# Start-up of the first superblock: how the input gain reaches SBUF, order of the Vector engine's work on the first x tiles, and pacing of the weight splits

A Trainium2 kernel in Tile, reviewed for correctness before it was run.

## The reference

~~~python
import functools
import jax, jax.numpy as jnp
from jax import lax
import numpy as np
D_MODEL = 1024
BATCH = 1
SEQ = 2048
DEPTH = 1
DEC_BATCH = 1
DEC_SEQ = 64
PAST_LEN = 512
CHUNK = 64
LEFT_CHUNKS = 8
WINDOW_ROWS = LEFT_CHUNKS * CHUNK
BAND = (LEFT_CHUNKS + 1) * CHUNK
D_MIX = D_MODEL
W_A = D_MIX // 2
H_A = 8
DH_A = W_A // H_A
W_B = D_MIX - W_A
H_B = 4
DK_B = W_B // H_B
DV_B = W_B // H_B
REL_CLIP = 128
GLA_BLOCK = 16
EPS = 1e-6
ATTN_SCALE = DH_A ** -0.5
NEG_INF = -1e30
N_IN = 4 * W_A + 4 * W_B
SPLITS = [W_A, 2 * W_A, 3 * W_A, 4 * W_A, 4 * W_A + W_B, 4 * W_A + 2 * W_B, 4 * W_A + 3 * W_B]
kernel_name = 'hymba_chunkattn_hgrn2_stream_step'
def rms_norm(x, g):
    xf = x.astype(jnp.float32)
    y = xf * lax.rsqrt(jnp.mean(xf * xf, axis=-1, keepdims=True) + EPS)
    return (y * g.astype(jnp.float32)).astype(x.dtype)
def band_attention(q, k, v, rel, valid, rel_bias):
    idx = jnp.clip(rel, -REL_CLIP, REL_CLIP) + REL_CLIP
    bias = rel_bias[:, idx].astype(jnp.float32)
    s = jnp.einsum('bnqhd,bnkhd->bnhqk', q, k).astype(jnp.float32) * ATTN_SCALE + bias
    s = jnp.where(valid[None, :, None], s, NEG_INF)
    p = jax.nn.softmax(s, axis=-1).astype(v.dtype)
    return jnp.einsum('bnhqk,bnkhd->bnqhd', p, v)
def prompt_attention(q, k, v, rel_bias):
    B, T, H, Dh = q.shape
    nc = T // CHUNK
    pad = ((0, 0), (WINDOW_ROWS, 0), (0, 0), (0, 0))
    kc = jnp.pad(k, pad).reshape(B, nc + LEFT_CHUNKS, CHUNK, H, Dh)
    vc = jnp.pad(v, pad).reshape(B, nc + LEFT_CHUNKS, CHUNK, H, Dh)
    kb = jnp.concatenate([kc[:, j:j + nc] for j in range(LEFT_CHUNKS + 1)], axis=2)
    vb = jnp.concatenate([vc[:, j:j + nc] for j in range(LEFT_CHUNKS + 1)], axis=2)
    qc = q.reshape(B, nc, CHUNK, H, Dh)
    band = jnp.arange(BAND)
    rel = jnp.arange(CHUNK)[:, None] + WINDOW_ROWS - band[None, :]
    key_chunk = jnp.arange(nc)[:, None] - LEFT_CHUNKS + (band // CHUNK)[None, :]
    valid = (key_chunk >= 0)[:, None, :]
    return band_attention(qc, kb, vb, rel, valid, rel_bias).reshape(B, T, H, Dh)
def sample_attention(q, k, v, ck, cv, rel_bias):
    B, T, H, Dh = q.shape
    R = ck.shape[1]
    kk = jnp.concatenate([ck, k], axis=1)[:, None]
    vv = jnp.concatenate([cv, v], axis=1)[:, None]
    qpos = PAST_LEN + jnp.arange(T)
    kpos = jnp.concatenate([PAST_LEN - R + jnp.arange(R), qpos])
    rel = qpos[:, None] - kpos[None, :]
    qch = qpos // CHUNK
    kch = kpos // CHUNK
    valid = ((kch[None, :] >= qch[:, None] - LEFT_CHUNKS) & (kch[None, :] <= qch[:, None])
             & (kpos[None, :] >= 0))[None]
    return band_attention(q[:, None], kk, vv, rel, valid, rel_bias)[:, 0]
def gla_recurrence(q, k, v, logf, s0):
    B, T, H, DK = q.shape
    DV = v.shape[-1]
    f32 = jnp.float32
    q, k, v, logf = (a.astype(f32) for a in (q, k, v, logf))
    pad = (-T) % GLA_BLOCK
    if pad:
        pw = ((0, 0), (0, pad), (0, 0), (0, 0))
        q, k, v, logf = (jnp.pad(a, pw) for a in (q, k, v, logf))
    nb = (T + pad) // GLA_BLOCK
    def blocks(a):
        return a.reshape(B, nb, GLA_BLOCK, H, a.shape[-1]).swapaxes(0, 1)
    mask = jnp.tril(jnp.ones((GLA_BLOCK, GLA_BLOCK), dtype=bool))
    def step(S, inp):
        qb, kb, vb, gb = inp
        b = jnp.cumsum(gb, axis=1)
        qt = qb * jnp.exp(b)
        kt = kb * jnp.exp(-b)
        A = jnp.where(mask, jnp.einsum('bthk,bshk->bhts', qt, kt), 0.0)
        o = jnp.einsum('bthk,bhkv->bthv', qt, S) + jnp.einsum('bhts,bshv->bthv', A, vb)
        bl = b[:, -1]
        S = jnp.exp(bl)[..., None] * S + jnp.einsum('bshk,bshv->bhkv', kb * jnp.exp(bl[:, None] - b), vb)
        return S, o
    S, o = lax.scan(step, s0.astype(f32), (blocks(q), blocks(k), blocks(v), blocks(logf)))
    o = o.swapaxes(0, 1).reshape(B, nb * GLA_BLOCK, H, DV)[:, :T]
    return o, S.astype(s0.dtype)
def hgrn2_branch(hq, hf, hi, hg, lb, norm_g, s0):
    B, T, _ = hq.shape
    f = lb + (1.0 - lb) * jax.nn.sigmoid(hf.astype(jnp.float32))
    logf = jnp.log(f)
    kk = 1.0 - f
    q = jax.nn.silu(hq)
    heads = lambda a: a.reshape(B, T, H_B, a.shape[-1] // H_B)
    o, S = gla_recurrence(heads(q), heads(kk), heads(hi), heads(logf), s0)
    o = rms_norm(o.astype(hq.dtype), norm_g).reshape(B, T, W_B)
    return o * jax.nn.silu(hg), S
def mixer_layer(x, ln_g, w_in, lb, norm_g, w_out, attn_fn, s0):
    B, T, _ = x.shape
    aq, ak, av, ag, hq, hf, hi, hg = jnp.split(rms_norm(x, ln_g) @ w_in, SPLITS, axis=-1)
    heads = lambda a: a.reshape(B, T, H_A, DH_A)
    k = heads(ak)
    v = heads(av)
    o_a = attn_fn(heads(aq), k, v).reshape(B, T, W_A) * jax.nn.silu(ag)
    o_b, S = hgrn2_branch(hq, hf, hi, hg, lb, norm_g, s0)
    y = x + jnp.concatenate([o_a, o_b], axis=-1) @ w_out
    return y, k, v, S
def setup_inputs(seed: int = 0) -> dict:
    key = jax.random.key(seed)
    ks = jax.random.split(key, 12)
    f32 = jnp.float32
    R = min(WINDOW_ROWS, PAST_LEN)
    return {
        'x_prompt': jax.random.normal(ks[0], (BATCH, SEQ, D_MODEL), f32),
        'x_sample': jax.random.normal(ks[1], (DEC_BATCH, DEC_SEQ, D_MODEL), f32),
        'cache_attn_k': jax.random.normal(ks[2], (DEPTH, DEC_BATCH, R, H_A, DH_A), f32),
        'cache_attn_v': jax.random.normal(ks[3], (DEPTH, DEC_BATCH, R, H_A, DH_A), f32),
        'state_hgrn': 0.5 * jax.random.normal(ks[4], (DEPTH, DEC_BATCH, H_B, DK_B, DV_B), f32),
        'ln_in_g': 1.0 + 0.02 * jax.random.normal(ks[5], (DEPTH, D_MODEL), f32),
        'w_in': jax.random.normal(ks[6], (DEPTH, D_MODEL, N_IN), f32) * D_MODEL ** -0.5,
        'rel_bias': 0.1 * jax.random.normal(ks[7], (DEPTH, H_A, 2 * REL_CLIP + 1), f32),
        'lb_gamma': 0.1 * jax.random.normal(ks[8], (DEPTH + 1, W_B), f32),
        'hg_norm_g': 1.0 + 0.02 * jax.random.normal(ks[9], (DEPTH, H_B, DV_B), f32),
        'w_out': jax.random.normal(ks[10], (DEPTH, D_MIX, D_MODEL), f32) * D_MIX ** -0.5,
        'ln_f_g': 1.0 + 0.02 * jax.random.normal(ks[11], (D_MODEL,), f32),
    }
def reference(x_prompt, x_sample, cache_attn_k, cache_attn_v, state_hgrn, ln_in_g, w_in,
              rel_bias, lb_gamma, hg_norm_g, w_out, ln_f_g):
    lb_all = jnp.cumsum(jax.nn.softmax(lb_gamma.astype(jnp.float32), axis=0), axis=0)
    hp, hs = x_prompt, x_sample
    B, T, _ = x_prompt.shape
    prompt_rows = min(WINDOW_ROWS, T)
    s0_prompt = jnp.zeros((B, H_B, DK_B, DV_B), x_prompt.dtype)
    kp_l, vp_l, sp_l, ks_l, vs_l, ss_l = [], [], [], [], [], []
    for l in range(DEPTH):
        attn_p = functools.partial(prompt_attention, rel_bias=rel_bias[l])
        attn_s = functools.partial(sample_attention, ck=cache_attn_k[l], cv=cache_attn_v[l],
                                   rel_bias=rel_bias[l])
        hp, kp, vp, sp = mixer_layer(hp, ln_in_g[l], w_in[l], lb_all[l], hg_norm_g[l], w_out[l],
                                     attn_p, s0_prompt)
        hs, kd, vd, sd = mixer_layer(hs, ln_in_g[l], w_in[l], lb_all[l], hg_norm_g[l], w_out[l],
                                     attn_s, state_hgrn[l])
        kp_l.append(kp[:, T - prompt_rows:])
        vp_l.append(vp[:, T - prompt_rows:])
        sp_l.append(sp)
        ks_l.append(kd)
        vs_l.append(vd)
        ss_l.append(sd)
    y_prompt = rms_norm(hp, ln_f_g)
    y_sample = rms_norm(hs, ln_f_g)
    new_k_prompt = jnp.stack(kp_l)
    new_v_prompt = jnp.stack(vp_l)
    new_hgrn_prompt = jnp.stack(sp_l)
    new_k_sample = jnp.stack(ks_l)
    new_v_sample = jnp.stack(vs_l)
    new_hgrn_sample = jnp.stack(ss_l)
    return (y_prompt, y_sample, new_k_prompt, new_v_prompt, new_hgrn_prompt,
            new_k_sample, new_v_sample, new_hgrn_sample)
_drawn_inputs = setup_inputs
def setup_inputs(seed=0):
    import zlib
    import numpy as np
    out = dict(_drawn_inputs(seed))
    spreads = {}
    factors = {'cache_attn_k': 2.909, 'rel_bias': 8.0, 'hg_norm_g': 7.435, 'ln_f_g': 2.821}
    for name, (base, spread) in spreads.items():
        noise = np.random.default_rng([zlib.crc32(name.encode()), seed]).standard_normal(out[name].shape)
        drawn = base * np.exp(spread * noise) if base else spread * noise
        out[name] = __import__('jax').numpy.asarray(drawn.astype(out[name].dtype))
    for name, factor in factors.items():
        out[name] = (out[name] * factor).astype(out[name].dtype)
    return out
~~~

## The kernel before

This version passed the check below.

Parts that the change does not touch are left out, as marked.

~~~python
from contextlib import ExitStack
import concourse.bass as bass
import concourse.tile as tile
from concourse import mybir
from concourse.masks import make_identity
from concourse._compat import with_exitstack
F32 = mybir.dt.float32
F32R = mybir.dt.float32r
U32 = mybir.dt.uint32
AF = mybir.ActivationFunctionType
ALU = mybir.AluOpType
ENG = mybir.EngineType
PSUM = bass.MemoryType.PSUM
DRAM = bass.MemoryType.DRAM
P = 128
D = 1024
KT = D // P
SEQ = 2048
DEC = 64
WIN = 512
NPAIR = 4
NHB = 4
EPS = 1e-6
WBUFS = 4
RAWB = 2
XNB = 3
PRB = 4
VTB = 3
BIG = 1e30
NEVER = 1e30
QUEUE = 800.0
SUPER = [
# ... lines 33 to 37 left out
NMAX = 576
JOBS = [[(k, g) for g in range(4) for k in ("hf", "hq", "hi", "hg", "pg", "pq", "pk", "pv")] for _ in SUPER]
JOBS[-1][-12:] = [("hf", 3), ("hq", 3), ("pv", 2), ("pq", 2), ("pk", 2), ("hi", 3), ("hg", 3), ("pg", 2), ("pv", 3),
                  ("pq", 3), ("pk", 3), ("pg", 3)]
class Plan:
    def __init__(self):
# ... lines 44 to 47 left out
        self.stuck = 0
    def spawn(self, gen, prio=1):
        self.count += 1
        th = [prio, self.count, gen, None]
# ... lines 52 to 54 left out
    def _ready(self, want):
        if want is None:
            return True
        if callable(want):
            return want()
        return self._when(want) <= self.now
    def _when(self, want):
        if isinstance(want, tuple):
# ... lines 63 to 66 left out
    def pump(self):
        moved = True
        any_ = False
        while moved:
            moved = False
            for th in list(self.threads):
                while self._ready(th[3]):
                    moved = any_ = True
                    try:
                        th[3] = next(th[2])
                        if th[3] is None:
                            th[3] = self.now + 1.0
                    except StopIteration:
                        self.threads.remove(th)
                        break
                if moved:
                    break
        return any_
    def skip(self):
        times = [self._when(th[3]) for th in self.threads if th[3] is not None and not callable(th[3])]
        times = [t for t in times if t < NEVER]
        self.stuck = 0 if times else self.stuck + 1
        assert self.stuck < 1000, "no thread can go on"
        self.now = max(self.now, min(times)) if times else self.now + 100.0
    def main(self, gen):
        for want in gen:
            self.pump()
            while not self._ready(want):
                if not self.pump() and not self._ready(want):
                    if not callable(want):
                        times = [self._when(th[3]) for th in self.threads if th[3] is not None and not callable(th[3])]
                        self.now = min(times + [self._when(want)])
                    else:
                        self.skip()
    def drain(self):
        while self.threads:
            if not self.pump():
                self.skip()
    def mm(self, n, slow=False):
        self.now += 10.0 + 1.66 * n if slow else 12.0 + n / 2.37
    def pe(self):
        return self.now + 400.0
    def _on(self, e, ns, t):
        start = max(self.now, self.free[e], t)
        self.free[e] = start + ns
        return start + ns + 150.0
# ... lines 113 to 118 left out
    def dma(self, kbytes, t=0.0):
        start = max(self.now, self.free["S"], t)
        self.free["S"] = start + kbytes * 2.8
        return self.free["S"] + 3500.0
class Tok:
# ... lines 124 to 127 left out
    def n(self):
        return sum(t <= self.plan.now for t in self.at)
    def when(self):
        return min(self.at) if self.at else NEVER
    def take(self):
        self.at.remove(min(self.at))
    def get(self):
        while not self.n:
            yield self
        self.take()
    def put(self, k=1, t=0.0):
        self.at += [t] * k
@with_exitstack
def hymba_step(
# ... lines 142 to 147 left out
    state_in,
    ln_in_g,
    w_in,
    rel_rev,
# ... lines 152 to 163 left out
):
# ... lines 165 to 172 left out
    cst = ctx.enter_context(tc.tile_pool(name="cst", bufs=1))
    wk = ctx.enter_context(tc.tile_pool(name="wk", bufs=2))
    dr = ctx.enter_context(tc.tile_pool(name="dr", bufs=1, space=DRAM))
    ps = ctx.enter_context(tc.tile_pool(name="ps", bufs=2, space=PSUM))
    C = Plan()
    uid = [0]
    def T(pool_, shape, dt, tag, **kw):
        uid[0] += 1
        return pool_.tile(list(shape), dt, tag=tag, name=f"{tag}_{uid[0]}", **kw)
    def psum(tag, shape=(P, 512), bufs=1):
        return T(ps, shape, F32, tag, bufs=bufs)
    def acc_ps():
        return psum("acc", bufs=2)
    def s_ps():
        return psum("s", (P, 2, 512))
    def tr_ps():
# ... lines 189 to 196 left out
    def transpose(out, x, idn):
        pe.transpose(out, x, idn)
        C.now += 110.0
    tk = {k: Tok(C, n) for k, n in dict(acc=2, s_ps=1, tr=2, pv=1, g=1, pr=PRB, ph=2, sig=2, vT=VTB, mixa=2,
                                     w=WBUFS, raw=RAWB, xn=XNB, kv0=1, kv1=1, rec=1, sga=2, bias0=1, bias1=1, gf=1, gi=1, gg=1,
                                     ck=1, slot=4, x4=0, x5=0).items()}
    ident = T(cst, [P, P], F32, "ident")
    make_identity(nc, ident)
    ones = T(cst, [P, P], F32R, "ones")
    mask = T(cst, [P, P], U32, "mask")
    eps_t = T(cst, [P, 1], F32, "eps")
# ... lines 208 to 214 left out
    st_p = [None] * NHB
    have = set()
    def constants():
        pool.memset(eps_t, EPS)
        pool.memset(one_t, 1.0)
        maskf = asb[:, 0]
        pool.memset(maskf, 1.0)
        dve.tensor_copy(ones, maskf)
        pool.affine_select(out=maskf, in_=maskf, pattern=[[1, P]], compare_op=ALU.is_ge, fill=0.0,
                           base=0, channel_multiplier=-1)
        dve.tensor_copy(mask, maskf)
        pool.memset(reset, 1.0)
        pool.memset(reset.rearrange("p (b t) -> p b t", t=32)[:, :, 0:1], 0.0)
        pool.memset(asb, 0.0)
    def forget_bounds():
        lmx = T(cst, [P, NHB], F32, "lmx")
        le = T(cst, [P, 2, NHB], F32, "le")
        dve.tensor_tensor(lmx, lbg[:, 0], lbg[:, 1], ALU.max)
        for i in range(2):
            dve.tensor_sub(le[:, i], lbg[:, i], lmx)
        t = C.dve(300)
        yield lambda: "r1" in have
        act.activation(le, le, AF.Exp)
        t = C.act(8, t)
        yield lambda: "s1" in have
        dve.tensor_add(lmx, le[:, 0], le[:, 1])
        dve.reciprocal(lmx, lmx)
        dve.tensor_mul(lb, le[:, 0], lmx)
        dve.tensor_scalar(oml, lb, -1.0, 1.0, ALU.mult, ALU.add)
        C.dve(400, t)
        have.add("bounds")
    mixd = [T(dr, [8, P, b[1]], F32, f"mixd{i}") for i, b in enumerate(SUPER)]
    carry = [[T(dr, [P, 4, 512], F32, f"carry{s}_{p}") for p in range(NPAIR)] for s in range(len(SUPER) - 1)]
    biasd = [T(dr, [P, 2, 640], F32, f"biasd{p}") for p in range(NPAIR)]
    wd = [T(dr, [P, 2, KT, P], F32, f"wd{nt}") for nt in range(32)]
    wod = [T(dr, [P, 2, 4, 512], F32, f"wod{i}") for i in range(7)]
    pa = ctx.enter_context(tc.tile_pool(name="pa", bufs=1))
    px = ctx.enter_context(tc.tile_pool(name="px", bufs=1))
    stkG = ExitStack()
    pg = stkG.enter_context(tc.tile_pool(name="pg", bufs=1, side="right"))
    g_in = T(px, [P, D], F32, "gin")
    xh = T(px, [P, KT, NMAX], F32R, "xh")
    xl = T(px, [P, KT, NMAX], F32R, "xl")
    def w_pair():
        return T(px, [P, 2, KT, P], F32R, "w", bufs=WBUFS)
    def raw_tile():
        return T(px, [P, KT, P], F32, "wraw", bufs=RAWB)
    def rstd_of(ss, rows, n):
        r = T(wk, [P, 1], F32, "rstd", bufs=4)
        act.activation(r[:rows], ss[:rows], AF.Ln, bias=eps_t[:rows], scale=1.0 / n)
        act.activation(r[:rows], r[:rows], AF.Exp, scale=-0.5)
        return r
    def x_rows(sb, c, rows):
        if c < WIN:
            tok = SUPER[sb][0] + c
            return x_prompt[tok : tok + rows, :]
        return x_sample[:rows, :]
    x_there = {}
    x_left = {(-1, 0): True, (-1, 1): True}
    def x_tile(sb, half, c, here=None, gain=None):
        off, bn = SUPER[sb][3][half]
        rows = min(P, off + bn - c)
        if here is None:
            yield from tk["xn"].get()
            xn = T(px, [P, D], F32, "xn", bufs=XNB)
            sp.dma_start(xn[:rows], x_rows(sb, c, rows))
            t = C.dma(512)
        else:
            xn, t = here
        if half and not sb:
            yield lambda: x_there.get((0, 0, 0), (0, 0))[0] == 4
        yield "A", t
        yield from tk["ck"].get()
        junk = T(wk, [P, D], mybir.dt.bfloat16, "ck", bufs=1)
        ss = T(wk, [P, 1], F32, "ss", bufs=4)
        act.activation(junk[:rows], xn[:rows], AF.Square, accum_out=ss[:rows])
        r = rstd_of(ss, rows, D)
        tk["ck"].put()
        t = C.act(1700, t)
        have.add(f"r{c // P}")
        if not sb:
            yield lambda: "gain" in have and (not half or x_there.get((0, 0, 1), (0, 0))[0] == 4)
        g = g_in[:rows] if gain is None else gain
        cut = (slice(0, 512), slice(512, D)) if not sb else (slice(0, D),)
        ends = []
        for k0 in (0, 4):
            if k0 == 0 or not sb:
                c_ = cut[k0 // 4]
                yield "D", t
                dve.scalar_tensor_tensor(xn[:rows, c_], xn[:rows, c_], r[:rows], g[:, c_], ALU.mult, ALU.mult)
                t = C.dve(c_.stop - c_.start + 20, t)
                if k0:
                    have.add(f"s{c // P}")
            yield lambda: x_left.get((sb - 1, half), False)
            yield t
            tags = ("g", "tr") if sb else ("tr", "pv", "g")
            while not any(tk[x].n for x in tags):
                some = [tk[x].when() for x in tags]
                yield min(some) if min(some) < NEVER else C.now + 150.0
            tag = [x for x in tags if tk[x].n][0]
            tk[tag].take()
            pt = psum(tag, bufs={"g": 1, "pv": 1}.get(tag, 2))
            for kt in range(k0, k0 + 4):
                transpose(pt[:, (kt - k0) * P : (kt - k0) * P + rows], xn[:rows, kt * P : (kt + 1) * P],
                          ident[:rows, :rows])
            ends.append((k0, tag, pt, C.pe()))
            if k0 and here is None:
                tk["xn"].put(1, C.pe())
            C.spawn(x_split(sb, half, c, rows, *ends[-1]), 0 if sb or half else -1)
    def x_split(sb, half, c, rows, k0, tag, pt, t):
        yield "A", t
        src = pt.rearrange("p (j t) -> p j t", t=P)[:, :, :rows]
        dh = xh[:, k0 : k0 + 4, c : c + rows]
        dl = xl[:, k0 : k0 + 4, c : c + rows]
        act.copy(dh, src)
        t = C.act(512, t)
        there(sb, half, k0, 0, t)
        yield "D", t
        dve.tensor_sub(dl, src, f32(dh))
        t = C.dve(512, t)
        tk[tag].put(1, t)
        there(sb, half, k0, 1, t)
    def there(sb, half, k0, part, t):
        for key in ((sb, half, part), (sb, half, part, k0)):
            n, last = x_there.get(key, (0, 0.0))
            x_there[key] = (n + 1, max(last, t))
    def x_ready(sb, half, part, k0):
        tiles = (SUPER[sb][3][half][1] + P - 1) // P
        n, t = x_there.get((sb, half, part, k0), (0, 0.0))
        return n == tiles and t <= C.now
    order = []
    feature = dict(hf=20, hq=16, hi=24, hg=28, pg=12, pq=0, pk=4, pv=8)
    for sb, jobs in enumerate(JOBS):
        order += [(sb, feature[k] + g) for k, g in jobs]
    w_at = {}
    raws = {}
    def weights():
        for j, (sb, nt) in enumerate(order):
            if sb:
                yield lambda: j - 1 in w_at
                yield from tk["w"].get()
                w = w_pair()
                sp.dma_start(f32(w), wd[nt])
                t = C.dma(1024)
                w_at[j] = (w, t, t)
                continue
            if j in raws:
                raw, t, tok = raws.pop(j)
            else:
                yield from tk["raw"].get()
                raw = raw_tile()
                sp.dma_start(raw, w_in[nt].rearrange("p (k n) -> p k n", k=KT))
                t, tok = C.dma(512), "raw"
            C.spawn(w_split(j, nt, raw, t, tok), 2)
    def w_split(j, nt, raw, t, tok):
        yield "P", t
        yield lambda: j == 0 or j - 1 in w_at
        yield from tk["w"].get()
        w = w_pair()
        if j < 3:
            pool.tensor_copy(w[:, 0], raw)
            t = C.pool(700, t)
        else:
            dve.tensor_copy(w[:, 0], raw)
            t = C.dve(540, t)
        th = t
        yield "P", t
        for k in range(0, KT, 2):
            pool.tensor_sub(w[:, 1, k : k + 2], raw[:, k : k + 2], f32(w[:, 0, k : k + 2]))
            t = C.pool(320, t)
            if k == 0:
                w_at[j] = (w, th, t + 2500.0)
            if k < KT - 2:
                yield "P", t - 300.0
        if tok:
            tk[tok].put()
        yield t
        sp.dma_start(wd[nt], f32(w))
        C.dma(1024)
    def out_weights():
        for a in range(4):
            for tag in ("raw", "raw", "xn", "xn"):
                yield from tk[tag].get()
            r0, r1 = (raw_tile().rearrange("p k n -> p (k n)") for _ in range(2))
            stage = [T(px, [P, D], F32, "xn", bufs=XNB) for _ in range(2)]
            sp.dma_start(r0, w_out[a * P : (a + 1) * P, :])
            sp.dma_start(r1, w_out[(a + 4) * P : (a + 5) * P, :])
            yield "A", C.dma(1024)
            b11, b12, b21, b22 = r0[:, :512], r0[:, 512:], r1[:, :512], r1[:, 512:]
            state = dict(n=0, t=C.now)
            cols = [slice(c, c + 256) for c in (0, 256)]
            def split(i, src):
                st = stage[state["n"] % 2]
                t = max(state["t"], state.get(state["n"] - 2, 0.0))
                state["n"] += 1
                for c in cols:
                    yield "A", t
                    act.copy(f32r(st[:, c]), src[:, c])
                    t = C.act(256, t)
                    yield "P", t
# ... lines 415 to 430 left out
            yield from split(4, t3)
            tk["ck"].put(1, state["t"])
            yield from minus(b12, b12, b11)
            yield from minus(b22, b22, b12)
            yield from minus(b21, b21, b22)
            for i, src in ((3, b12), (2, b22), (6, b21)):
                yield from split(i, src)
            for tag, n in (("raw", 2), ("xn", 2)):
                tk[tag].put(n, C.now + 4000.0)
            yield C.now + 6000.0
    def project(j, ranges, evac, close=True, ready=None):
        yield lambda: j in w_at
        w, th, tl = w_at[j]
        yield th
        if ready:
            yield lambda: ready(0, 0)
        for off, bn in ranges:
            yield from tk["acc"].get()
            acc = acc_ps()
            n = 0
            for i, (wi, x) in enumerate(((0, xh), (0, xl), (1, xh))):
                if i == 2:
                    yield tl
                for kt in range(KT):
                    if ready and i < 2 and kt % 4 == 0:
                        yield lambda: ready(i, kt)
                    mm(acc[:, :bn], w[:, wi, kt, :], x[:, kt, off : off + bn], bn,
                       start=(kt == 0 and i == 0), stop=(kt == KT - 1 and i == 2))
                    n += 1
                    if n % 2 == 0:
                        yield None
            C.spawn(evac(acc[:, :bn], off, bn, C.pe()), 0)
        if close:
            tk["w"].put(1, C.pe())
    def silu_to(dst, tok=None):
        def ev(acc, off, bn, t):
            if tok:
                yield lambda: tok()
            yield from tk["sig"].get()
            yield "A", t
            sig = T(wk, [P, 512], F32, "sig", bufs=2)
            act.activation(sig[:, :bn], acc, AF.Exp, scale=-1.0)
            act.activation(sig[:, :bn], sig[:, :bn], AF.Ln, bias=one_t)
            act.activation(sig[:, :bn], sig[:, :bn], AF.Exp, scale=-1.0)
            t = C.act(3.4 * bn, t)
            yield "D", t
# ... lines 477 to 482 left out
    QW = 704
    ql = T(pa, [P, 2, QW], F32R, "ql")
    def split_k(src, kd, c0, n, t):
        c = slice(c0, c0 + n)
        for h in range(2):
            act.copy(kd[own[h], h, c], src[own[h]])
            t = C.act(n, t)
            yield "D", t
# ... lines 491 to 494 left out
    def split_v(src, v, t0, nt, rows, t):
        s4 = src.rearrange("p t (h d) -> p t h d", h=2)
        dh = v[:rows, t0 : t0 + nt, 0::3, :]
        act.copy(dh, s4)
        t = C.act(nt * P, t)
        yield "D", t
# ... lines 501 to 506 left out
    def new_rows(src, off, bn, p, out_p, out_s, tok, t):
        full = bn // P
        segs = [(a, b, rows, out) for a, b, rows, out in ((0, full, P, out_p), (full, full + 1, bn - full * P, out_s))
                if rows and out is not None]
        if not segs:
            tok.put(1, t)
            return
# ... lines 514 to 521 left out
        for a, b, rows, out in segs:
            s3 = pt[:rows, a * P : b * P].rearrange("p (t d) -> p t d", d=P)
            yield from tk["sig"].get()
            yield "D", t
            st = T(wk, [P, 512], F32, "sig", bufs=2).rearrange("p (t d) -> p t d", d=P)
            dve.tensor_copy(st[:rows, : b - a], s3)
            t = C.dve((b - a) * P)
            yield t
# ... lines 530 to 537 left out
    def split_rows(src, v, h, t0, nt, rows, t):
        s = src.rearrange("p (h a t j) -> p h a t j", h=2, a=2, t=nt)[:, h]
        hi, lo = (v[:rows, h, t0 : t0 + nt, x, :].rearrange("p t (a j) -> p a t j", a=2) for x in (h, 1 - h))
        act.copy(hi, s)
        t = C.act(nt * 64 + 80, t)
        yield "D", t
# ... lines 544 to 553 left out
    def turn_rows(tile_, bn, t):
# ... lines 555 to 557 left out
        if bn > full:
            parts.append((full, bn - full, (bn - full) // 32))
        backs = []
        for c, n, nb in parts:
            uid[0] += 1
            room = dr.tile([nb * 32, 4, n // nb], F32, tag=f"way{uid[0]}", name=f"way{uid[0]}")
            to = room.rearrange("(b i) a x -> a i b x", b=nb)
            for a in range(4):
                sp.dma_start(to[a], tile_[32 * a : 32 * a + 32, c : c + n].rearrange("p (b x) -> p b x", b=nb))
            backs.append((tile_[: nb * 32, c : c + 4 * (n // nb)], room, C.dma(n / 2)))
        for d, room, t in backs:
            yield t
# ... lines 570 to 579 left out
    def load_bias(sb, p, d, h):
        yield from tk[f"bias{h}"].get()
        if "bias" not in room:
            room["bias"] = T(wk, [P, 2, 640], F32, "bias", bufs=1)
        nb = d.bias = room["bias"]
        if sb:
            sp.dma_start(nb[:, h], biasd[p][:, h])
            d.bias_at[h] = C.dma(330)
            return
        if not h:
            return
        sp.dma_start(nb[:, :, 384:640], wind[2 * p : 2 * p + 2].rearrange("h k c -> k h c"))
# ... lines 592 to 606 left out
    def pair_jobs(sb, p):
        t0, n = SUPER[sb][:2]
        last = sb == len(SUPER) - 1
        smp = n > WIN
        d = Pair()
# ... lines 612 to 617 left out
        def open_(h):
            yield from tk[f"kv{h}"].get()
            if "kd" not in room:
                room["kd"] = T(pa, [P, 2, WIN + NMAX], F32R, "kd")
                room["v"] = T(pa, [P, 2, 9, 2, 64], F32R, "v")
# ... lines 623 to 630 left out
            d.open[h] = True
            C.spawn(load_bias(sb, p, d, h), 1)
        def ev_q(acc, off, bn, t):
            c = slice(off, off + bn)
# ... lines 635 to 839 left out
    def attend(d, g0, h, prs, mixes, before, mine):
# ... lines 841 to 844 left out
        yield max(prs[0][0][1], prs[1][0][1]) + 300.0
        def piece(kt, b):
            pr = prs[b][0][0]
            nk = min(5, b0 + b + 1) * P
# ... lines 849 to 1146 left out
    def rec_block(r, off, bn, lastb):
# ... lines 1148 to 1189 left out
        E = v3(eb)[:, :, 31]
# ... lines 1191 to 1218 left out
        A = asb
# ... lines 1220 to 1284 left out
        S = None if t0 + off == 0 else st_p[h]
        outs = []
        for i, (cc, nbk, smp) in enumerate(chunks):
# ... lines 1288 to 1306 left out
            S = new
# ... lines 1308 to 1359 left out
    NPROD = 7
    ADDS = [[(0, 0)], [(0, 0)], [], [(0, 1), (1, 1)], [], [(0, 1)], [(1, 0)]]
# ... lines 1362 to 1500 left out
    def sample_parts(slot):
# ... lines 1502 to 1506 left out
        for a in range(2):
            act.copy(m[a][:, :, :DEC], mr[:, 4 * a : 4 * a + 4])
            t = C.act(256, t)
        yield "D", t
# ... lines 1511 to 1515 left out
    def out_bank():
        tags = ("acc", "g", "tr", "pv")
        late = done_a.get(len(SUPER) - 1, 0) >= NPAIR * WIN
        while True:
            late = done_a.get(len(SUPER) - 1, 0) >= NPAIR * WIN
            some = tags if late else tags[:2]
            if any(tk[x].n for x in some):
                break
            yield min((tk[x] for x in some), key=Tok.when)
        tag = [x for x in some if tk[x].n][0]
        tk[tag].take()
        return tag, psum(tag, bufs={"g": 1, "pv": 1}.get(tag, 2))
    def out_step(i, k):
        if i == "s":
            yield from out_sample()
            return
        yield lambda: (i, k) in a_at and k in wo and i in outp
        m, t = a_at[i, k]
        w, tw = wo[k]
        yield max(t, tw)
        bank = yield from out_bank()
        n = 0
        for kt in range(4):
            for a, b in ((0, 0), (1, 0), (0, 1)):
                mm(bank[1], m[a][:, kt], w(b, kt), 512, start=n == 0, stop=n == 11)
                n += 1
                if n % 2 == 0:
                    yield None
        tk["slot"].put(1, C.pe())
        C.spawn(out_adds(i, k, bank, C.pe()), 0)
    def out_add(o, tile_, half, part, t, e="D"):
        yield lambda: len(o["res"]) > tile_
        t = max(t, o["t"][tile_])
        x = o["res"][tile_][half]
# ... lines 1550 to 1559 left out
        if o["left"][tile_][half] == 0:
            C.spawn(out_norm(o, tile_, half, t), 0)
        return t
    def out_adds(i, k, bank, t):
        o = outp[i]
        u = reset if i % 2 else asb.rearrange("p c t -> p (c t)")
        if k == 0:
            yield lambda: i < 2 or outp[i - 2]["u"] == 4
            yield "A", t
            act.copy(u, bank[1])
            o["u"] = 1
            C.act(512, t)
        elif k in (2, 4):
            yield lambda: o["u"] == k // 2
            yield "D", t
# ... lines 1575 to 1589 left out
    def out_norm(o, tile_, half, t):
        rows = o["rows"]
        x = o["res"][tile_]
        end = o is outp.get(len(pairs) - 1)
        yield "A", t
        yield from tk["ck"].get()
# ... lines 1596 to 1599 left out
        tk["ck"].put()
        if tile_ not in o["first"]:
            o["first"].add(tile_)
            b0 = T(wk, [P, 1], F32, "b0", bufs=4)
            yield "D", t
            dve.tensor_scalar(b0[:rows], ss[:rows], 1.0 / D, EPS, ALU.mult, ALU.add)
            C.dve(10, t)
            o["b0"][tile_] = b0
# ... lines 1608 to 1613 left out
        y = o["y"][tile_]
        if x[3] is not None and not end:
            yield "D", t
            dve.scalar_tensor_tensor(x[3][:rows], x[3][:rows], r[:rows], g_in[:rows], ALU.mult, ALU.mult)
            t = C.dve(1070, t)
            yield t
            sp.dma_start(y, x[3][:rows])
            C.dma(512 * rows / P)
        else:
            for a in range(2):
                c = slice(a * 512, a * 512 + 512)
                yield "D", t
                dve.scalar_tensor_tensor(x[a][:rows], x[a][:rows], r[:rows], g_in[:rows, c], ALU.mult, ALU.mult)
                t = C.dve(530, t)
                yield t
                sp.dma_start(y[:, c], x[a][:rows])
                C.dma(256 * rows / P)
        for tag in x[2]:
            tk[tag].put(1, C.now + 4000.0)
    def out_sample():
        yield lambda: "s" in a_at and "s" in outp and len(wo) == NPROD
        m, t = a_at["s"]
        yield t
        o = outp["s"]
        for group, halves in (((0,), (0, 1)), ((1,), (0,)), ((3, 5), (1,))):
            bank = yield from out_bank()
            for n, k in enumerate(group):
                w = wo[k][0]
                for kt in range(4):
                    start, stop = n == 0 and kt == 0, n == len(group) - 1 and kt == 3
                    f = m[int(k in (1, 5))][:, kt]
                    for a in ((1, 0) if stop else (0, 1)):
                        if a:
                            mm(bank[1][:DEC], f[:, :DEC], w(1, kt), 512, start=False, stop=False)
                        else:
                            mm(bank[1][: 2 * DEC], f, w(0, kt), 512, start=start, stop=stop)
                    yield None
            C.spawn(sample_adds(bank, halves), 0)
        tk["slot"].put(1, C.pe())
    def sample_adds(bank, halves):
        o = outp["s"]
        t = max(C.pe(), o["t"][0])
        yield "A", t
        yield from tk["pr"].get()
        lo = T(wk, [P, 640], F32, "pr", bufs=PRB)
        act.copy(lo[:DEC, :512], bank[1][DEC : 2 * DEC])
        t = C.act(512, t)
        for half in halves:
            yield "D", t
            x = o["res"][0][half]
            dve.tensor_add(x[:DEC], x[:DEC], bank[1][:DEC])
            dve.tensor_add(x[:DEC], x[:DEC], lo[:DEC, :512])
            t = C.dve(1100, t)
            o["left"][0][half] -= 1
            if o["left"][0][half] == 0:
                C.spawn(out_norm(o, 0, half, t), 0)
        tk["pr"].put(1, t)
        tk[bank[0]].put(1, t)
    nsb = len(SUPER)
    def program():
        constants()
        kroom = f32(T(pa, [P, 2, WIN + NMAX], F32R, "kd")).rearrange("p a c -> p (a c)")
        vroom = f32(T(pa, [P, 2, 9, 2, 64], F32R, "v")).rearrange("p h t s d -> p (h t s d)")
        act.dma_start(g_in[0:1], ln_in_g.rearrange("(o d) -> o d", o=1))
        act.dma_start(lbg, lb_gamma)
        act.dma_start(g_norm, hg_norm_g)
        xr0 = [T(px, [P, D], F32, "xn", bufs=XNB) for _ in range(3)] + [kroom[:, :D]]
        wr0 = [raw_tile(), raw_tile(), kroom[:, D : 2 * D].rearrange("p (k n) -> p k n", k=KT),
               vroom[:, :D].rearrange("p (k n) -> p k n", k=KT)]
        for tag, n in (("raw", 2), ("xn", 3), ("kv0", 1), ("kv1", 1)):
            for _ in range(n):
                tk[tag].take()
        landed = {}
        C.now = 900.0
        for what, i in (("x", 0), ("x", 1), ("w", 0), ("x", 2), ("w", 1), ("x", 3), ("w", 2), ("w", 3)):
            if what == "x":
                sp.dma_start(xr0[i], x_rows(0, i * P, P))
            else:
                sp.dma_start(wr0[i], w_in[order[i][1]].rearrange("p (k n) -> p k n", k=KT))
            landed[what, i] = C.dma(640) - 1800.0
        turn_windows()
        for i in range(4):
            raws[i] = (wr0[i], landed["w", i], "raw" if i < 2 else None)
        spin = psum("g")
        gps = s_ps()
        tk["g"].take()
        tk["s_ps"].take()
        C.now = 1400.0
        C._on("P", 4000.0, 0.0)
        def first_x():
            for c in range(4):
                C.spawn(x_tile(0, c // 2, c * P, (xr0[c], landed["x", c]),
                               gps.rearrange("p a c -> p (a c)")), 0)
            yield lambda: x_there.get((0, 1, 1), (0, 0))[0] == 4
            tk["xn"].put(3, C.now)
            yield "A", C.now
            act.copy(g_in, gps.rearrange("p a c -> p (a c)"))
            tk["s_ps"].put(1, C.act(1024))
            for a in (f32(ql[64:128, 0]), f32(ql[0:64, 1])):
                yield "P", 0.0
                pool.memset(a, 0.0)
                C.pool(300)
            yield lambda: 3 in w_at
            tk["kv0"].put()
            tk["kv1"].put()
        def spinning():
            pe.matmul(spin[:, :P], ident, ident, start=True, stop=True)
        C.spawn(first_x(), 0)
        C.spawn(forget_bounds(), 1)
        C.spawn(weights(), 2)
        for _ in range(4):
            spinning()
            C.now += 400.0
            yield None
        for a in range(2):
            pe.matmul(gps[:, a], f32(ones)[0:1], g_in[0:1, a * 512 : a * 512 + 512], start=True, stop=True)
            C.now += 1000.0
            yield None
        have.add("gain")
        for _ in range(3):
            spinning()
            C.now += 330.0
            yield None
        tk["g"].put()
        j = 0
        for sb in range(nsb):
            last = sb == nsb - 1
            halves = SUPER[sb][3]
            blocks = SUPER[sb][2]
            if sb == 2:
                C.spawn(out_weights(), 3)
            made = {}
            for u, (kind, g) in enumerate(JOBS[sb]):
                if u == len(JOBS[sb]) - 8:
                    if last:
                        C.spawn(out_load(0), 1.5)
                        C.spawn(out_load(1), 1.6)
                        for rows in (out_rows_w(), out_rows_g(), out_rows_x(), out_rows_a()):
                            C.spawn(rows, 2)
                    else:
                        for half in range(2):
                            off, bn = SUPER[sb + 1][3][half]
                            for c in range(off, off + bn, P):
                                C.spawn(x_tile(sb + 1, half, c), 0.5 + 0.1 * half)
                if (kind[0], g) not in made:
                    d, evs = made[kind[0], g] = (head_jobs if kind[0] == "h" else pair_jobs)(sb, g)
                    C.spawn((recurrence if kind[0] == "h" else attention)(d), 1)
                evac = made[kind[0], g][1][kind[1]]
                if u in (1, len(JOBS[sb]) - 1):
                    for half in range(2):
                        yield from project(j - 1, [halves[half]], before, half == 1,
# ... lines 1765 to 1767 left out
                        if u > 1:
                            x_left[sb, half] = True
                elif u not in (0, len(JOBS[sb]) - 2):
                    yield from project(j, blocks, evac)
                before = evac
# ... lines 1773 to 1775 left out
    def wo_load(k, w):
        for part in range(2):
            hi = w(part, None)
            for r, c in hi:
                sp.dma_start(f32(r), wod[k][:, part, c])
        wo[k] = (lambda part, kt: w(part, kt), C.dma(2048))
    def flat4(hi, lo):
        def w(part, kt):
            x = (hi, lo)[part]
            if kt is None:
                return [(x.rearrange("p (k n) -> p k n", k=4), slice(0, 4))]
            return x[:, kt * 512 : kt * 512 + 512]
        return w
    def out_rows_g():
        yield lambda: done_g.get((len(SUPER) - 1, 3), 0) >= WIN
        yield C.now + 5000.0
        stkG.close()
        pw = ctx.enter_context(tc.tile_pool(name="pw", bufs=1, side="right"))
        turns = [0]
        def slot():
# ... lines 1796 to 1800 left out
            return m[:, 0], m[:, 1]
        more.append(lambda: T(pw, [P, 512], F32, "rest"))
        tk["x5"].put()
        C.spawn(out_parts(slot), 1)
        wo_load(0, flat4(*(T(pw, [P, 4 * 512], F32R, f"b11{x}") for x in "hl")))
    def out_rows_w():
        yield lambda: len(order) - 1 in w_at
        for k in (1, 2):
            ws = []
            for _ in range(2):
                yield from tk["w"].get()
                ws.append(w_pair().rearrange("p a k n -> p (a k n)"))
            wo_load(k, flat4(*ws))
    def out_rows_x():
        yield lambda: (len(SUPER) - 1, 1) in x_left
        sp.dma_start(g_in, ln_f_g.rearrange("(o d) -> o d", o=1).broadcast_to([P, D]))
        hi = xh.rearrange("p k n -> p (k n)")
        lo = xl.rearrange("p k n -> p (k n)")
# ... lines 1819 to 1823 left out
    def halves_of(hs, ls):
        def w(part, kt):
            x = (hs, ls)[part]
            if kt is None:
                return [(x[i], slice(2 * i, 2 * i + 2)) for i in range(2)]
            return x[kt // 2][:, kt % 2]
        return w
    def out_rows_a():
        yield lambda: "scores" in have
        hi = T(pa, [P, 2, WIN + NMAX], F32R, "kd").rearrange("p a c -> p (a c)")[:, : 4 * 512]
        q = T(pa, [P, 2, QW], F32R, "q")
# ... lines 1835 to 1847 left out
_INS = ['x_prompt', 'x_sample', 'cache_attn_k', 'cache_attn_v', 'state_hgrn', 'ln_in_g', 'w_in',
        'rel_bias', 'lb_gamma', 'hg_norm_g', 'w_out', 'ln_f_g']
_OUTS = [((2048, 1024), 'float32'), ((64, 1024), 'float32'), ((512, 512), 'float32'), ((512, 512), 'float32'),
         ((4, 128, 128), 'float32'), ((64, 512), 'float32'), ((64, 512), 'float32'), ((4, 128, 128), 'float32')]
_SHAPES = [(1, 2048, 1024), (1, 64, 1024), (1, 1, 512, 8, 64), (1, 1, 512, 8, 64), (1, 1, 4, 128, 128),
           (1, 1, 64, 8, 64), (1, 1, 64, 8, 64), (1, 1, 4, 128, 128)]
def _layout(name, a):
# ... lines 1855 to 1861 left out
    if name == 'state_hgrn':
        return a.reshape(4, 128, 128)
    if name == 'ln_in_g':
        return a.reshape(1024)
    if name == 'w_in':
# ... lines 1867 to 1876 left out
def kernel(**inputs):
# ... lines 1878 to 1884 left out
    for name in _INS:
        a = _np.ascontiguousarray(_layout(name, _np.asarray(inputs[name])))
        arrays[f"in_{name}_dram"] = a
        args.append(nc.dram_tensor(f"in_{name}_dram", a.shape, _mybir.dt.from_np(a.dtype), kind="ExternalInput").ap())
    for i, (shape, dtype) in enumerate(_OUTS):
        dt = _mybir.dt.from_np(_np.dtype(dtype))
        args.append(nc.dram_tensor(f"out_{i}_dram", shape, dt, kind="ExternalOutput").ap())
# ... lines 1892 to 1896 left out
~~~

## The change

The change shortens the start of the kernel. The RMSNorm gain is broadcast to all 128 partitions of `g_in` by one DMA, in place of a one-row load, two PE matmuls into PSUM and a later copy. The low-part subtractions and the forget-gate bounds are emitted after the normalising multiplies that the first transposes need. The fourth weight split moves its high copy to GpSimd, and each projection waits for its low weights two k-tiles at a time instead of by one estimated delay.

~~~diff
--- before.py
+++ after.py
@@ -235,9 +235,9 @@
         t = C.dve(300)
         yield lambda: "r1" in have
         act.activation(le, le, AF.Exp)
         t = C.act(8, t)
-        yield lambda: "s1" in have
+        yield lambda: "s3" in have
         dve.tensor_add(lmx, le[:, 0], le[:, 1])
         dve.reciprocal(lmx, lmx)
         dve.tensor_mul(lb, le[:, 0], lmx)
         dve.tensor_scalar(oml, lb, -1.0, 1.0, ALU.mult, ALU.add)
@@ -270,9 +270,9 @@
             return x_prompt[tok : tok + rows, :]
         return x_sample[:rows, :]
     x_there = {}
     x_left = {(-1, 0): True, (-1, 1): True}
-    def x_tile(sb, half, c, here=None, gain=None):
+    def x_tile(sb, half, c, here=None):
         off, bn = SUPER[sb][3][half]
         rows = min(P, off + bn - c)
         if here is None:
             yield from tk["xn"].get()
@@ -292,10 +292,10 @@
         tk["ck"].put()
         t = C.act(1700, t)
         have.add(f"r{c // P}")
         if not sb:
-            yield lambda: "gain" in have and (not half or x_there.get((0, 0, 1), (0, 0))[0] == 4)
-        g = g_in[:rows] if gain is None else gain
+            yield lambda: not half or x_there.get((0, 0, 1), (0, 0))[0] == 4
+        g = g_in[:rows]
         cut = (slice(0, 512), slice(512, D)) if not sb else (slice(0, D),)
         ends = []
         for k0 in (0, 4):
             if k0 == 0 or not sb:
@@ -328,8 +328,10 @@
         dl = xl[:, k0 : k0 + 4, c : c + rows]
         act.copy(dh, src)
         t = C.act(512, t)
         there(sb, half, k0, 0, t)
+        if not sb:
+            yield lambda: f"s{2 * half + 1}" in have
         yield "D", t
         dve.tensor_sub(dl, src, f32(dh))
         t = C.dve(512, t)
         tk[tag].put(1, t)
@@ -355,9 +357,9 @@
                 yield from tk["w"].get()
                 w = w_pair()
                 sp.dma_start(f32(w), wd[nt])
                 t = C.dma(1024)
-                w_at[j] = (w, t, t)
+                w_at[j] = (w, t, [t] * 4)
                 continue
             if j in raws:
                 raw, t, tok = raws.pop(j)
             else:
@@ -370,9 +372,9 @@
         yield "P", t
         yield lambda: j == 0 or j - 1 in w_at
         yield from tk["w"].get()
         w = w_pair()
-        if j < 3:
+        if j < 4:
             pool.tensor_copy(w[:, 0], raw)
             t = C.pool(700, t)
         else:
             dve.tensor_copy(w[:, 0], raw)
@@ -382,9 +384,10 @@
         for k in range(0, KT, 2):
             pool.tensor_sub(w[:, 1, k : k + 2], raw[:, k : k + 2], f32(w[:, 0, k : k + 2]))
             t = C.pool(320, t)
             if k == 0:
-                w_at[j] = (w, th, t + 2500.0)
+                w_at[j] = (w, th, [])
+            w_at[j][2].append(t + 400.0)
             if k < KT - 2:
                 yield "P", t - 300.0
         if tok:
             tk[tok].put()
@@ -448,11 +451,12 @@
             yield from tk["acc"].get()
             acc = acc_ps()
             n = 0
             for i, (wi, x) in enumerate(((0, xh), (0, xl), (1, xh))):
-                if i == 2:
-                    yield tl
                 for kt in range(KT):
+                    if i == 2 and kt % 2 == 0:
+                        yield lambda: len(tl) > kt // 2
+                        yield tl[kt // 2]
                     if ready and i < 2 and kt % 4 == 0:
                         yield lambda: ready(i, kt)
                     mm(acc[:, :bn], w[:, wi, kt, :], x[:, kt, off : off + bn], bn,
                        start=(kt == 0 and i == 0), stop=(kt == KT - 1 and i == 2))
@@ -1673,9 +1677,8 @@
     def program():
         constants()
         kroom = f32(T(pa, [P, 2, WIN + NMAX], F32R, "kd")).rearrange("p a c -> p (a c)")
         vroom = f32(T(pa, [P, 2, 9, 2, 64], F32R, "v")).rearrange("p h t s d -> p (h t s d)")
-        act.dma_start(g_in[0:1], ln_in_g.rearrange("(o d) -> o d", o=1))
         act.dma_start(lbg, lb_gamma)
         act.dma_start(g_norm, hg_norm_g)
         xr0 = [T(px, [P, D], F32, "xn", bufs=XNB) for _ in range(3)] + [kroom[:, :D]]
         wr0 = [raw_tile(), raw_tile(), kroom[:, D : 2 * D].rearrange("p (k n) -> p k n", k=KT),
@@ -1684,32 +1687,28 @@
             for _ in range(n):
                 tk[tag].take()
         landed = {}
         C.now = 900.0
-        for what, i in (("x", 0), ("x", 1), ("w", 0), ("x", 2), ("w", 1), ("x", 3), ("w", 2), ("w", 3)):
+        for what, i in (("x", 0), ("g", 0), ("x", 1), ("w", 0), ("x", 2), ("w", 1), ("x", 3), ("w", 2), ("w", 3)):
             if what == "x":
                 sp.dma_start(xr0[i], x_rows(0, i * P, P))
+            elif what == "g":
+                sp.dma_start(g_in, ln_in_g.rearrange("(o d) -> o d", o=1).broadcast_to([P, D]))
             else:
                 sp.dma_start(wr0[i], w_in[order[i][1]].rearrange("p (k n) -> p k n", k=KT))
             landed[what, i] = C.dma(640) - 1800.0
         turn_windows()
         for i in range(4):
             raws[i] = (wr0[i], landed["w", i], "raw" if i < 2 else None)
         spin = psum("g")
-        gps = s_ps()
         tk["g"].take()
-        tk["s_ps"].take()
         C.now = 1400.0
         C._on("P", 4000.0, 0.0)
         def first_x():
             for c in range(4):
-                C.spawn(x_tile(0, c // 2, c * P, (xr0[c], landed["x", c]),
-                               gps.rearrange("p a c -> p (a c)")), 0)
+                C.spawn(x_tile(0, c // 2, c * P, (xr0[c], landed["x", c])), 0)
             yield lambda: x_there.get((0, 1, 1), (0, 0))[0] == 4
             tk["xn"].put(3, C.now)
-            yield "A", C.now
-            act.copy(g_in, gps.rearrange("p a c -> p (a c)"))
-            tk["s_ps"].put(1, C.act(1024))
             for a in (f32(ql[64:128, 0]), f32(ql[0:64, 1])):
                 yield "P", 0.0
                 pool.memset(a, 0.0)
                 C.pool(300)
@@ -1720,20 +1719,11 @@
             pe.matmul(spin[:, :P], ident, ident, start=True, stop=True)
         C.spawn(first_x(), 0)
         C.spawn(forget_bounds(), 1)
         C.spawn(weights(), 2)
-        for _ in range(4):
+        for _ in range(12):
             spinning()
-            C.now += 400.0
-            yield None
-        for a in range(2):
-            pe.matmul(gps[:, a], f32(ones)[0:1], g_in[0:1, a * 512 : a * 512 + 512], start=True, stop=True)
-            C.now += 1000.0
-            yield None
-        have.add("gain")
-        for _ in range(3):
-            spinning()
-            C.now += 330.0
+            C.now += 440.0
             yield None
         tk["g"].put()
         j = 0
         for sb in range(nsb):
~~~

## The check

The check is the build for the chip, then a run in the instruction-level simulator with its race detector on. The run must end, and the outputs must be finite and agree with the reference within bounds. The ways it can end:

A. it passes
B. a data race: two accesses to the same memory (SBUF, PSUM or DRAM) that nothing orders, a PSUM bank conflict among them
C. a semaphore race: a wait that different increments can meet, or an increment or clear that is not ordered with a wait and can change what the wait sees
D. deadlock or hang: instructions wait on each other for ever, whether the build finds the cycle, the simulator stops, or the run times out
E. NaN or inf turns up in an output or on the way
F. wrong values: finite, but they differ from the reference by more than the check allows
G. a read of memory that was never written or still holds another tile's data, or an access out of bounds
H. the build refuses the kernel: no space, an operand or instruction that the hardware rules do not allow, or a check of the builder such as low-precision accumulation
I. the chip stops the program with an error

## The review, before the run

**Bank tokens in the first x tiles (least trust).** `x_split` now does `yield lambda: f"s{2 * half + 1}" in have` before `dve.tensor_sub(dl, src, f32(dh))`. Only after that sub does `tk[tag].put(1, t)` return the PSUM bank, so a bank is held until another tile has made progress.
- Half 0 must reach `have.add("s1")`, which comes after tile 1's second multiply and before its second bank request.
- Banks that can be held by then are tile 0 `k0=0`, tile 0 `k0=4` and tile 1 `k0=0`, which makes three.
- The tags for `sb == 0` are `("tr", "pv", "g")`. With `g` held by the spin tile, `tr=2` and `pv=1` still give three, so s1 is reached with no bank to spare.
- Tile 1's fourth bank comes from a released sub or from `g`, which the main program returns unconditionally.

Half 1 cannot take banks early. It waits for `x_there[(0,0,0)] == 4`, then for `(0,0,1) == 4` before its first multiply. All half-0 banks are then back, and the same count of three reaches s3.

**Bounds moved to s3.** `forget_bounds` now waits for s3, so evacuations that need `bounds` may hold an `acc` bank longer. The x tiles take no `acc` bank and need nothing from the projections, so s3 arrives whether or not the main program is blocked there. If the hf evacuation waits for `bounds`, recurrence work cannot take `tr` or `g` during half 1 before s3 either. `s1` and `s3` are added only when `sb == 0`, and the new wait sits under `if not sb`, so later superblocks do not meet it.

**Gain.** `g_in` is written in full by `sp.dma_start(g_in, ln_in_g...broadcast_to([P, D]))`, emitted before `first_x` is spawned. Every multiply that reads it is therefore emitted later, and Tile orders the read after the write. `out_rows_x` already loads `ln_f_g` with the same form. `x_tile` has lost its `gain` argument, and both visible call sites fit the new signature. No visible wait on `"gain"` remains. The values equal the gain exactly.

**PSUM `s` and `g`.** `gps` is gone together with both its `take` and its `put` on `s_ps`, so the token starts at 1 and is balanced. `spin` gets 12 matmuls instead of 7, is never read, and `g` is returned once.

**Weight times.** `w_at[j]` now holds a list.
- In superblock 0 it gets one entry per `k` in 0, 2, 4, 6, each appended after its sub is emitted.
- `project` waits `len(tl) > kt // 2` at `kt` = 0, 2, 4, 6, which needs indices 0 to 3.
- Later superblocks use `[t] * 4`. The lambda reads `kt` while the generator is suspended at that yield, so late binding is harmless.
- A matmul on `w[:, 1, kt]` can no longer be emitted before the sub that writes it.

**Weight slot reuse.** The store `sp.dma_start(wd[nt], f32(w))` is emitted once the model clock reaches the last sub's `t`. The projection waits for `t + 400`, and `main` pumps threads at each yield and stops at the smallest pending time. The store therefore precedes `tk["w"].put` and any successor tile's first write.

**Borrowed rooms.** `kv0` and `kv1` are returned at `3 in w_at`, when later subs may still read `kroom` and `vroom`. The first pair job is at `u == 4`, after `project` has consumed all four entries of jobs 2 and 3. Every read is emitted before `kd` or `v` is allocated again.

**Job 3 on GpSimd.** Jobs 0 to 2 already do the same fp32 to F32R `pool.tensor_copy` from SBUF to SBUF. No PSUM operand is involved, which the Trainium skill's PSUM page forbids for GpSimd.

**Space and rules.** No SBUF or PSUM tile grows. The multiply reads `xn` and `g_in`, both starting at partition 0. The Trainium skill's VectorE page asks for the same quadrant, and this holds.

What stays open is that the emission order shifts through the whole kernel and parts of it are not visible. The token discipline seen here does not rest on exact times.

Chances: A 0.86, B 0.02, C 0.01, D 0.05, E 0.01, F 0.01, G 0.02, H 0.02, I 0.00.
Forecast: A

## The result

The version passed the check.

## An earlier try

An earlier version of this change read memory that it had not written, or went out of bounds:

~~~text
RuntimeError: Attempt to read data for sbuf tensor w_101_263 (id: 40) accessed memory that's uninitialized
~~~

From that version to this one:

~~~diff
--- before.py
+++ after.py
@@ -352,19 +352,19 @@
     raws = {}
     def weights():
         for j, (sb, nt) in enumerate(order):
             if sb:
                 yield lambda: j - 1 in w_at
                 yield from tk["w"].get()
                 w = w_pair()
                 sp.dma_start(f32(w), wd[nt])
                 t = C.dma(1024)
-                w_at[j] = (w, t, t)
+                w_at[j] = (w, t, [t] * 4)
                 continue
             if j in raws:
                 raw, t, tok = raws.pop(j)
             else:
                 yield from tk["raw"].get()
                 raw = raw_tile()
                 sp.dma_start(raw, w_in[nt].rearrange("p (k n) -> p k n", k=KT))
                 t, tok = C.dma(512), "raw"
             C.spawn(w_split(j, nt, raw, t, tok), 2)
@@ -379,19 +379,20 @@
         else:
             dve.tensor_copy(w[:, 0], raw)
             t = C.dve(540, t)
         th = t
         yield "P", t
         for k in range(0, KT, 2):
             pool.tensor_sub(w[:, 1, k : k + 2], raw[:, k : k + 2], f32(w[:, 0, k : k + 2]))
             t = C.pool(320, t)
             if k == 0:
-                w_at[j] = (w, th, t + 2500.0)
+                w_at[j] = (w, th, [])
+            w_at[j][2].append(t + 400.0)
             if k < KT - 2:
                 yield "P", t - 300.0
         if tok:
             tk[tok].put()
         yield t
         sp.dma_start(wd[nt], f32(w))
         C.dma(1024)
     def out_weights():
         for a in range(4):
@@ -445,21 +446,22 @@
         w, th, tl = w_at[j]
         yield th
         if ready:
             yield lambda: ready(0, 0)
         for off, bn in ranges:
             yield from tk["acc"].get()
             acc = acc_ps()
             n = 0
             for i, (wi, x) in enumerate(((0, xh), (0, xl), (1, xh))):
-                if i == 2:
-                    yield tl
                 for kt in range(KT):
+                    if i == 2 and kt % 2 == 0:
+                        yield lambda: len(tl) > kt // 2
+                        yield tl[kt // 2]
                     if ready and i < 2 and kt % 4 == 0:
                         yield lambda: ready(i, kt)
                     mm(acc[:, :bn], w[:, wi, kt, :], x[:, kt, off : off + bn], bn,
                        start=(kt == 0 and i == 0), stop=(kt == KT - 1 and i == 2))
                     n += 1
                     if n % 2 == 0:
                         yield None
             C.spawn(evac(acc[:, :bn], off, bn, C.pe()), 0)
         if close:
~~~

## Which parts matter

Each of these was run through the same check:

- the change without its part at lines 239 to 274 (from `yield lambda: "s1" in have`) of the kernel before: passed the check
- the change without its part at lines 1677 to 1691 (from `act.dma_start(g_in[0:1], ln_in_g.rearrange("(o d) -> o d", o=1))`) of the kernel before: read memory that it had not written, or went out of bounds ("RuntimeError: Attempt to read data for sbuf tensor gin_71_152 (id: 17) accessed memory that's partially uninitialized")

## Why

**Low weights (the riskiest place).** The order of emission fixes the order of dependences here. A matmul emitted before the `pool.tensor_sub` that fills its weights reads a part of the tile that nothing has written yet.

The earlier try kept `w_at[j] = (w, th, t + 2500.0)`, set after the first of four subs. `project` waited for that one number with `yield tl`. The other three subs sit behind `yield "P", t - 300.0`, so other GpSimd work in the model can push them past the estimate. That try failed with `Attempt to read data for sbuf tensor w_101_263 (id: 40) accessed memory that's uninitialized`.

The high half cannot be the unwritten part, because the copy into `w[:, 0]` is emitted before `w_at[j]` is set. In later superblocks one DMA fills the whole `w` before publication. That leaves `w[:, 1]` in superblock 0.

The repair makes the wait count facts. `w_at[j][2].append(t + 400.0)` runs after each sub is emitted, and `project` waits on `yield lambda: len(tl) > kt // 2` at `kt` = 0, 2, 4, 6. Four appends meet four thresholds, and each entry covers exactly the two k-tiles that follow. `tl` is the same list object that `w_split` appends to, so entries added after unpacking are seen. The `[t] * 4` of later superblocks has the same four entries. Waiting only on a time is what the earlier try did. Appending an entry before the `yield` that precedes its sub would allow the early read again (not run).

**Gain.** Every multiply in `x_tile` now reads `g_in[:rows]`, up to 128 partitions. The only early writer is `sp.dma_start(g_in, ln_in_g...broadcast_to([P, D]))`, emitted before `first_x` is spawned. Without the part at lines 1677 to 1691, `g_in` keeps its one-row load while its readers take all rows. That run failed on `gin_71_152` as "partially uninitialized". Reading `g_in[:rows]` in place of `gps` therefore needs the broadcast.

**Banks held for s1 and s3.** An `x_split` of half 0 keeps its bank until `"s1" in have`. In code order, `have.add(f"s{c // P}")` stands after a tile's second multiply and before its second bank request. When tile 1 gets there, at most three banks are out: two for tile 0 and one for tile 1. `tr` has two and `pv` has one, so three suffice while `spin` holds `g`. Half 1 starts its multiplies only after `(0, 0, 1)` counts 4, so the same count of three serves s3. With fewer banks, the splits could hold what tile 1 needs before it can set s1 (not run).

**Bounds.** `forget_bounds` now waits for s3 instead of s1. The version without the part at lines 239 to 274 passed, so this delay is not needed to pass the check. That part also holds the signature change, and a left-over `gain=None` is harmless since the body no longer reads it.

**Tokens.** `gps` went with both its `take` and its `put` on `s_ps`. `g` is still taken once and returned once.

**Not settled.** The evidence does not show which projection tripped the earlier try, or which part of the change made the 2500 margin too small. The kernel before passed with the same margin. The new wait in `x_split` and the move of the fourth weight copy to GpSimd were not run separately.

## On a chip

The pass says nothing about time, and a shorter start-up is the aim of the change. The Trainium skill's SBUF page says that GpSimd shares an SBUF port pair with VectorE as an exclusive lock, so the fourth copy moved to `pool` may stall against Vector work; this costs time, not correctness, and no chip run is shown.

## The review in hindsight

The forecast was right. The deciding step was "A matmul on `w[:, 1, kt]` can no longer be emitted before the sub that writes it", reached by matching four appends to indices 0 to 3. The earlier try failed on a `w` tile, which fits that hazard. The gain paragraph also named the full write of `g_in` that the left-out run showed to be needed.

The ranking is worth a second look. "Bank tokens in the first x tiles (least trust)" came first and D received 0.05, while G received 0.02. Both failing runs shown were reads of unwritten memory, at the low weights and at `g_in`, but in versions without the list wait or without the broadcast. The reviewed code has both, so those runs do not show the ranking to be wrong. The bank count itself was sound: three held against `tr=2` and `pv=1`.

## What to carry to other kernels

When instructions are emitted by cooperating generators, a wait on an estimated time does not guarantee that the writer has been emitted. An estimate that passed in one version can fail after neighbouring work moves, as `t + 2500.0` did here. Check that each reader waits on something recorded after its own writer was emitted, and count the entries against the thresholds. When a load is widened from one row to all partitions, check it together with every reader that now takes all rows.
